# A change to a kernel

A Trainium2 kernel in raw Bass. Each change is traced through the code before it is run; then its result is given, and at the end why.

## The inputs

From the reference program:

~~~python
D_MODEL = 1024
BATCH = 1
SEQ = 1024
DEPTH = 2
N_MIXERS = 2
PLE_DIM = 256
CONV_DIM = D_MODEL
CONV_WIDTH = 31
HEAD_DIM = 64
HEADS_PER_GROUP = 8
DILATION_GROUPS = ((128, 1), (512, 4), (2048, 16))
N_GROUPS = len(DILATION_GROUPS)
QKV_DIM = N_GROUPS * HEADS_PER_GROUP * HEAD_DIM
ATTN_OUT_DIM = HEADS_PER_GROUP * HEAD_DIM
BLOCK = 128
ROPE_THETA = 500000.0
ROT_DIM = HEAD_DIM // 4
EPS = 1e-6
NEG_INF = -1e30
N_CONV_LAYERS = (DEPTH + 1) // 2
N_ATTN_LAYERS = DEPTH // 2
OUT_SCALE = (2.0 * DEPTH) ** -0.5
PLE_SCALE = 0.5
DEPTH_2 = 1
GRID_W = 64
NA_HEADS = 8
NA_HEAD_DIM = 64
NA_WIDTH = NA_HEADS * NA_HEAD_DIM
NA_ROWS = 8
NA_COLS = 16
RET_HEADS = 4
RET_QK_DIM = 64
RET_V_DIM = 2 * RET_QK_DIM
RET_QK_WIDTH = RET_HEADS * RET_QK_DIM
RET_V_WIDTH = RET_HEADS * RET_V_DIM
RET_CHUNK = 128
ROPE_BASE = 10000.0
MIX_WIDTH = NA_WIDTH + RET_V_WIDTH
IN_WIDTH = 3 * NA_WIDTH + 2 * RET_QK_WIDTH + 2 * RET_V_WIDTH
D_FF = 4 * D_MODEL
NEG = -1e30
F32 = jnp.float32
def setup_inputs(seed=0):
    out = dict(first_inputs(seed))
    for name, value in second_inputs(seed + 1).items():
        if name != "x":
            out[name + "_2"] = value
    return out
def setup_inputs(seed=0):
    import zlib
    import numpy as np
    out = dict(_drawn_inputs(seed))
    spreads = {}
    factors = {'norm_g': 8.0,
     'conv_dw_b': 6.37,
     'conv_ln_g': 8.0,
     'conv_ln_b': 8.0,
     'attn_q_norm': 8.0,
     'attn_k_norm': 8.0,
     'ple_norm_g': 64.0,
     'na_rpb_2': 200.0,
     'ret_norm_gain_2': 51.17,
     'norm_mix_2': 10.303,
     'norm_mlp_2': 51.744,
     'norm_final_2': 19.182}
    for name, (base, spread) in spreads.items():
        noise = np.random.default_rng([zlib.crc32(name.encode()), seed]).standard_normal(out[name].shape)
        drawn = base * np.exp(spread * noise) if base else spread * noise
        out[name] = __import__('jax').numpy.asarray(drawn.astype(out[name].dtype))
    for name, factor in factors.items():
        out[name] = (out[name] * factor).astype(out[name].dtype)
    return out
~~~

## The kernel

This version passes the check below. Parts that the changes do not touch are left out, as marked.

~~~python
from collections import defaultdict
from contextlib import ExitStack, contextmanager
import concourse.bass as bass
from concourse import mybir
F32 = mybir.dt.float32
F32R = mybir.dt.float32r
I32 = mybir.dt.int32
ALU = mybir.AluOpType
ACT = mybir.ActivationFunctionType
AX = mybir.AxisListType
P = 128
D = 1024
T = 1024
KT = D // P
HALF = 512
PLE_K = 2
CONV_W = 31
PAD = CONV_W - 1
HD = 64
ROT_HALF = HD // 8
PAIRS = 4
GROUPS = 3
BLOCKS = T // P
GRID_W = 64
# ... lines 25 to 29 left out
SCALE = HD**-0.5
# ... lines 31 to 37 left out
POOL_TAPS = 11
# ... lines 39 to 52 left out
NA_KEYS = [(0, 4, False), (0, 4, False), (0, 5, True), (1, 5, True), (2, 5, True), (3, 5, True),
# ... lines 54 to 58 left out
class Tally:
# ... lines 60 to 63 left out
        self.ab = 0
    def now(self, name, back=0):
        at = self.base[name] - back
        for i, per in self.loops:
            at = i * per.get(name, 0) + at
        return at
    def next(self, name, n=1):
        self.base[name] += n
        return self.now(name)
    @contextmanager
    def loop(self, eng, count, **per):
        start = dict(self.base)
        with eng.Fori(0, count) as i:
            self.loops.append((i, per))
            yield i
            self.loops.pop()
        found = {k: v - start.get(k, 0) for k, v in self.base.items() if v != start.get(k, 0)}
        assert found == per, f"one pass raises {found}"
        for k, v in per.items():
            self.base[k] = start.get(k, 0) + count * v
class Region:
    def __init__(self, nc, *spans):
        self.nc, self.spans = nc, [list(s) for s in spans]
    def take(self, name, shape, dt=F32):
# ... lines 88 to 90 left out
        for span in self.spans:
            if span[1] - span[0] >= n:
                at = span[0]
# ... lines 94 to 97 left out
def build(nc, x, p, positions, vecs, dw, w, wp, rpb, decay, masks, na_masks, rot, mats, diffs, stats_dram, out,
          stop=99):
    with ExitStack() as ctx:
# ... lines 101 to 105 left out
        S = Semaphores()
# ... lines 107 to 116 left out
        HA = split_pair("HA", HA0, KT)
# ... lines 118 to 159 left out
        qT, kT, vT, q_in, k_in, cosT, sinT = (
# ... lines 161 to 167 left out
        mask = ra.take("mask", [P, 3 * P])
        st = ra.take("st", [P, GROUPS, BLOCKS, 2, 2])
# ... lines 170 to 173 left out
        sc = [at_q.take(f"sc{i}", [P, 2, 2 * P]) for i in range(2)]
# ... lines 175 to 201 left out
        AB = [ctx.enter_context(nc.psum_tensor(f"ps_{n}", [P, T], F32)) for n in "AB"]
# ... lines 203 to 205 left out
        UNITS = [(h, b) for h in range(2) for b in range(BLOCKS)]
# ... lines 207 to 227 left out
        def _(sp):
            n = Tally()
            def weight_pair(t):
                for q in range(2):
                    sp.wait_ge(S[f"w_ready{q}"], n.now(f"w_ready{q}"))
                    n.next(f"w_ready{q}")
                    sp.dma_start(w_raw[q][:, :, :], w[t + q]).then_inc(S[f"w_loaded{q}"], 16)
            for q in range(2):
                sp.sem_inc(S[f"w_ready{q}"], 1)
# ... lines 237 to 247 left out
            if stop == 2:
# ... lines 249 to 251 left out
                sp.wait_ge(S["stored"], 16 * PAIRS)
# ... lines 253 to 271 left out
        def _(pool):
# ... lines 273 to 275 left out
            def split_lo(q):
                pool.wait_ge(S["w_rounded"], n.next("w_rounded"))
                pool.tensor_tensor(w_lo[q][:, :, :], w_raw[q][:, :, :], w_hi[q][:, :, :].bitcast(F32),
                                   ALU.subtract).then_inc(S[f"w_ready{q}"], 1)
            def split_weights(q):
                pool.wait_ge(S[f"w_loaded{q}"], n.next(f"w_loaded{q}", 16))
                pool.wait_ge(S[f"lin_done{q}"], n.next(f"lin_done{q}"))
# ... lines 283 to 287 left out
            def add_taps(u, part, first=False):
                for j in range(ADD_ENDS[part], ADD_ENDS[part + 1]):
                    if j == 0:
                        pool.wait_ge(S["tap_product"], n.next("tap_product"))
                        if not first:
                            pool.wait_ge(S["y_ready"], n.now("y_ready"))
                            n.next("y_ready")
                    pool.wait_ge(S["tap_product"], n.next("tap_product"))
                    if j > 0:
                        pool.wait_ge(S["pool_tap"], n.now("pool_tap"))
                    pool.tensor_tensor(accp[u][:, :], (tap_out[0] if j == 0 else accp[u])[:, :],
                                       tap_out[(j + 1) % 2][:, :], ALU.add).then_inc(S["pool_tap"], 1)
# ... lines 300 to 322 left out
            with n.loop(pool, (N_USE - W_TILES["conv_in"]) // 2 - 1, w_loaded0=16, w_loaded1=16, lin_done0=1,
                        lin_done1=1, w_rounded=2):
# ... lines 325 to 331 left out
        def _(pe):
            n = Tally()
            def take_ab():
                b = n.ab
                n.ab ^= 1
                pe.wait_ge(S[f"ab_free{b}"], n.now(f"ab_free{b}"))
                n.next(f"ab_free{b}")
                return b
            def take_cd():
                b = n.cd
                n.cd ^= 1
                pe.wait_ge(S[f"cd_free{b}"], n.now(f"cd_free{b}"))
                n.next(f"cd_free{b}")
                return b
            def products(b, q, h, ks, w0=0, first=True, last=True):
                hi, lo = h
                for k in ks:
                    for step, (wt, act) in enumerate(((w_hi[q], hi), (w_hi[q], lo), (w_lo[q], hi))):
                        for c in range(2):
                            cols = slice(c * HALF, (c + 1) * HALF)
                            op = pe.matmul(AB[b][:, cols], wt[:, w0 + k, :], act[:, k, cols],
                                           start=(first and k == ks[0] and step == 0),
                                           stop=(last and k == ks[-1] and step == 2))
                return op
            def linear(q, h, pre=None):
                pe.wait_ge(S[f"w_ready{q}"], n.next(f"w_ready{q}"))
                b = take_ab()
                for k in range(KT):
                    if pre:
                        pre(k)
                    op = products(b, q, h, [k], first=(k == 0), last=(k == KT - 1))
                op.then_inc(S[f"lin_done{q}"], 1)
                return b
            def column_sums(src, m, b, first=True, last=True):
                for c in range(2):
                    cols = slice(c * HALF, (c + 1) * HALF)
                    op = pe.matmul(CD[b][:, cols], m[:, :], src[:, cols], start=first, stop=last)
# ... lines 369 to 372 left out
            def opening(q, h):
                split = n.base["h_ready"]
                linear(q, h, pre=lambda k: pe.wait_ge(S["h_ready"], split + k + 1))
                n.next("h_ready", KT)
                norm_stats()
            for b in range(2):
                pe.sem_inc(S[f"ab_free{b}"], 1)
            pe.wait_ge(S["ones_loaded"], 16)
            opening(0, HA)
            for t in range(1, 5):
                linear(t % 2, HA)
            with n.loop(pe, KT // 2 - 1, w_ready0=3, w_ready1=3, ab_free0=3, ab_free1=3):
                for t in range(6):
                    linear((t + 1) % 2, HA)
            linear(1, HA)
# ... lines 388 to 398 left out
            linear(0, HA, pre=z_ready)
            linear(1, HA)
            with n.loop(pe, KT // 2 - 1, w_ready0=1, w_ready1=1, ab_free0=1, ab_free1=1):
                for t in range(2):
                    linear(t, HA)
            def gated_side(h, p_sb):
                def side_tile(t):
                    pe.wait_ge(S[f"wp_loaded{t}"], n.next(f"wp_loaded{t}", 16))
                    b = take_ab()
                    for k in range(PLE_K):
                        for c in range(2):
                            cols = slice(c * HALF, (c + 1) * HALF)
                            op = pe.matmul(AB[b][:, cols], wp_sb[t][:, k, :], p_sb[k][:, cols],
                                           start=(k == 0), stop=(k == PLE_K - 1))
                    op.then_inc(S["side_done"], 1)
                opening(0, h)
# ... lines 415 to 417 left out
                linear(1, h)
                side_tile(1)
                with n.loop(pe, KT // 2 - 1, w_ready0=1, w_ready1=1, ab_free0=2, ab_free1=2, wp_loaded0=16,
                            wp_loaded1=16):
                    for t in range(2):
                        linear(t, h)
# ... lines 424 to 429 left out
            def scores(u, keys, q, k):
                h, bq = UNITS[u]
                k0, nk = keys(bq)
                b = take_ab()
                rows = slice(HD * h, HD * h + HD)
                for c in range(0, nk, 4):
                    cn = min(4, nk - c)
                    op = pe.matmul(AB[b][:, c * P:(c + cn) * P], q[rows, bq * P:(bq + 1) * P],
                                   k[rows, (k0 + c) * P:(k0 + c + cn) * P], start=True, stop=True)
# ... lines 439 to 444 left out
            def values(u, b, keys, t, v):
                h, bq = UNITS[u]
                k0, nk = keys(bq)
                pe.wait_ge(S["turned_copied"], n.next("turned_copied"))
                for c in range(nk):
                    op = pe.matmul(CD[b][:, OC:T], t[u % 2][:, c * P:(c + 1) * P],
                                   v[:, k0 + c, HD * h:HD * h + HD], start=(c == 0), stop=(c == nk - 1))
                op.then_inc(S["unit_done"], 1)
            def attention(keys, q, k, v_t, s, t, v):
                slots = {}
                for u in range(len(UNITS) + 2):
                    if u < len(UNITS):
                        scores(u, keys, q, k)
                    if u == 1:
                        turn(lambda c: v_t[:, c * P:(c + 1) * P], BLOCKS)[1].then_inc(S["v_turned"], 1)
                    if 1 <= u <= len(UNITS):
                        pe.wait_ge(S["probs_ready"], n.next("probs_ready"))
                        _, nk = keys(UNITS[u - 1][1])
                        slots[u - 1], op = turn(lambda c: s[(u - 1) % 2][:, c * P:(c + 1) * P], nk)
# ... lines 464 to 478 stand in the diff
                        turn(lambda c: vT[:, c * P:(c + 1) * P], BLOCKS)[1].then_inc(S["v_turned"], 1)
                    if 1 <= u <= BLOCKS:
                        pe.wait_ge(S["probs_ready"], n.next("probs_ready"))
                        nk, s = attn_keys(g, u - 1)[1], sc[(u - 1) % 2]
                        slots[u - 1], op = turn(lambda c: s[:, c // nk, c % nk * P:(c % nk + 1) * P], 2 * nk)
                        op.then_inc(S["turned"], 1)
                    if u >= 2:
                        k0, nk, _ = attn_keys(g, u - 2)
                        pe.wait_ge(S["turned_copied"], n.next("turned_copied"))
                        for h in range(2):
                            for c in range(nk):
                                at = (h * nk + c) * P
                                op = pe.matmul(CD[slots[u - 2]][:, T - P + HD * h:T - P + HD * h + HD],
# ... lines 492 to 497 stand in the diff
            def linear_around(q, at, middle):
                pe.wait_ge(S[f"w_ready{q}"], n.next(f"w_ready{q}"))
                b = take_ab()
# ... lines 501 to 511 stand in the diff
                pe.wait_ge(S["O_scaled"], n.next("O_scaled"))
                b = take_cd()
                for c in range(2):
                    half = CD[b][:, c * HALF:(c + 1) * HALF]
                    todo = [(0, 4 * c + i, half[:, i * P:(i + 1) * P], ident[:, :]) for i in range(4)]
                    todo += [(1, 2 * r + c, half.rearrange("p (t r) -> p r t", r=4)[:, r, :], ident[:, :])
                             for r in range(4)]
                    todo += [(2, r // 2, half.rearrange("p (t r) -> p r t", r=16)[:, r, :],
                              ident[:, (r % 2) * HD + c * 32:(r % 2) * HD + c * 32 + 32]) for r in range(16)]
                    for i, (g, blk, dst, sel) in enumerate(todo):
                        op = pe.matmul(dst, O[:, g, blk, :], sel, start=(i == 0), stop=(i == len(todo) - 1),
                                       skip_group_check=True)
# ... lines 524 to 543 stand in the diff
                return
            def ys_ready(k):
                pe.wait_ge(S["ys_ready"], k + 1)
            def out_half(t, half, pre=None):
                if half == 0:
                    pe.wait_ge(S[f"w_ready{t}"], n.next(f"w_ready{t}"))
                b = take_ab()
                for k in range(PAIRS):
                    if pre:
                        pre(k)
                    op = products(b, t, YS, [k], w0=half * PAIRS, first=(k == 0), last=(k == PAIRS - 1))
                op.then_inc(S["half_done"] if half == 0 else S[f"lin_done{t}"], 1)
# ... lines 556 to 562 left out
            gated_side(HA, p_b)
# ... lines 564 to 567 left out
            with n.loop(pe, PAIRS // 2, w_ready0=3, w_ready1=3, ab_free0=19, ab_free1=19, cd_free0=18, cd_free1=18,
# ... lines 569 to 573 left out
                for t in range(2):
                    linear(t, HB)
                    linear(t ^ 1, HB)
                    if t == 1:
                        turn_out()
                    linear(t, HB)
                    attention(lambda bq: NA_KEYS[bq][:2], nqT, nkT, nvT, nsc, npt, nV)
                turn_out()
            with n.loop(pe, RET_HEADS // 2, w_ready0=3, w_ready1=3, ab_free0=11, ab_free1=11, cd_free0=5, cd_free1=5,
                        rqk_ready=1, r_sq_ready=2):
                def evacuated(b):
                    pe.wait_ge(S[f"ab_free{b}"], n.now(f"ab_free{b}"))
                bq = linear(0, HB)
                bk = linear(1, HB)
# ... lines 588 to 591 left out
                bv = linear(0, HB)
                linear(1, HB)
# ... lines 594 to 596 left out
                v_copied = n.now(f"cd_free{turned}")
                pe.wait_ge(S["rqk_ready"], n.next("rqk_ready"))
                for h in range(2):
                    rows = slice(HD * h, HD * h + HD)
                    slots = []
                    for jt in range(BLOCKS + 1):
                        if jt < BLOCKS:
                            b = take_ab()
                            slots.append(b)
                            for c in range(2):
                                cols = slice(c * HALF, (c + 1) * HALF)
                                op = pe.matmul(AB[b][:, cols], rkT[rows, jt * P:(jt + 1) * P], rqT[rows, cols],
# ... lines 609 to 613 left out
                        if jt >= 1:
                            evacuated(slots[jt - 1])
                            for c in range(2):
                                cols = slice(c * HALF, (c + 1) * HALF)
# ... lines 618 to 620 left out
                    if h == 0:
                        bv = linear(0, HB)
                    pe.wait_ge(S[f"cd_free{out_b}"], n.now(f"cd_free{out_b}"))
                    column_sums(r_m1, ones, take_cd()).then_inc(S["r_sum"], 1)
                    if h == 0:
                        linear(1, HB)
# ... lines 627 to 629 left out
                        v_copied = n.now(f"cd_free{turned}")
# ... lines 631 to 636 left out
            linear(0, HB, pre=mix_ready)
            linear(1, HB)
            with n.loop(pe, KT // 2 - 1, w_ready0=1, w_ready1=1, ab_free0=1, ab_free1=1):
                for t in range(2):
                    linear(t, HB)
            if stop < 6:
                return
            def down():
                def u_ready(k):
                    pe.wait_ge(S["u_ready"], n.next("u_ready"))
                linear(0, HB, pre=u_ready)
                for t in range(1, KT):
                    linear(t % 2, HB)
            opening(0, HA)
            for t in range(1, KT):
                linear(t % 2, HA)
            down()
            with n.loop(pe, FF_CHUNKS - 1, w_ready0=8, w_ready1=8, ab_free0=8, ab_free1=8, u_ready=KT):
                for t in range(KT):
                    linear(t % 2, HA)
# ... lines 657 to 659 left out
        def _(act):
# ... lines 661 to 664 left out
            def after(name):
                act.wait_ge(S[name], n.next(name))
            def pass_ab(count=1):
                for _ in range(count):
                    n.next(f"ab_free{n.ab}")
                    n.ab ^= 1
            def after_ab():
                b = n.ab
                n.ab ^= 1
                act.wait_ge(S[f"ab_free{b}"], n.next(f"ab_free{b}"))
# ... lines 675 to 679 left out
            def inverse_root(dst, b, scale, done):
                act.activation(dst, CD[b][:, :], ACT.Ln, scale=scale, bias=eps[:, :]).then_inc(S[f"cd_free{b}"], 1)
                act.wait_ge(S[f"cd_free{b}"], n.now(f"cd_free{b}"))
# ... lines 683 to 687 left out
            def absorb(gain, hi, xs):
                settle()
                act.activation(hi, xs, ACT.Identity, scale=gain).then_inc(S["hi_ready"], 1)
                act.wait_ge(S["ssum_added"], n.now("ssum_added"))
# ... lines 692 to 694 left out
            def round_weights(q, first=False):
                act.wait_ge(S[f"w_loaded{q}"], n.next(f"w_loaded{q}", 16))
                if not first:
                    act.wait_ge(S[f"lin_done{q}"], n.next(f"lin_done{q}"))
# ... lines 699 to 702 left out
            for k in range(KT):
                act.wait_ge(S[f"x_loaded{k}"], 16)
                absorb(col("norm0", k), HA[0][:, k, :], X[:, k, :])
                if k in (1, 3):
                    round_weights(k // 2, first=True)
# ... lines 708 to 711 left out
            def tap_products(u, c, part):
                if part == 0:
                    act.wait_ge(S["glu_ready"], n.next("glu_ready"))
                    act.wait_ge(S["tap_product"], n.now("tap_product"))
# ... lines 716 to 719 left out
                for j in range(TAP_ENDS[part], TAP_ENDS[part + 1]):
                    at = CONV_W - POOL_TAPS + j
                    if j != 1:
                        sums = 0 if j == 0 else max(j - 2, 1)
                        act.wait_ge(S["pool_tap"], n.now("pool_tap") + sums)
                    act.activation(tap_out[j % 2][:, :], ypad[u][:, at:at + T], ACT.Identity,
                                   scale=act_dw[:, at:at + 1]).then_inc(S["tap_product"], 1)
# ... lines 727 to 729 left out
            def sigmoid():
                pass_ab()
                after_ab()
                act.activation(sig[:, :], sig[:, :], ACT.Sigmoid).then_inc(S["sig_ready"], 1)
            def gate(c):
                after_ab()
# ... lines 736 to 751 left out
            with n.loop(act, KT // 2 - 1, ab_free0=3, ab_free1=3, w_loaded0=48, w_loaded1=48, lin_done0=3,
                        lin_done1=3, glu_ready=2, act_dw_ready=2, pool_tap=2 * (POOL_TAPS - 1),
# ... lines 754 to 774 left out
            for k in range(KT + 1):
# ... lines 776 to 779 left out
                if k >= 1:
                    after("ln_gated")
                    act.copy(HA[0][:, k - 1, :], Y[:, k - 1, :]).then_inc(S["z_hi"], 1)
            def absorb_sum(name, h):
                with n.loop(act, KT // 2, ab_free0=1, ab_free1=1, ssum_added=2) as i:
                    for t in range(2):
                        after_ab()
                        absorb(dcol(name, i * 2 + t), h[0][:, i * 2 + t, :], X[:, i * 2 + t, :])
            absorb_sum("ple0", HB)
            def gated_side(layer, name, h, p_sb):
# ... lines 790 to 794 left out
                def side_pass(i, last):
                    for t in range(2):
                        m = i * 2 + t
                        after_ab()
# ... lines 799 to 802 left out
                        if not last:
                            act.dma_start(wp_sb[t][:, :, :], wp[layer, m + 2]).then_inc(S[f"wp_loaded{t}"], 16)
                with n.loop(act, KT // 2 - 1, ab_free0=2, ab_free1=2, x_new=2, ssum_added=2) as i:
# ... lines 806 to 809 left out
            gated_side(0, "norm1", HA, p_a)
# ... lines 811 to 815 left out
            act.dma_start(mask[:, :], masks).then_inc(S["mask_loaded"], 16)
            def attention(keys, s, t, v, stats):
                def probabilities(u):
                    h, bq = UNITS[u]
                    nk = keys(bq)[1]
                    after_ab()
                    act.activation(s[u % 2][:, 0:nk * P], s[u % 2][:, 0:nk * P], ACT.Exp, scale=-1.0,
# ... lines 823 to 828 left out
                for u in range(len(UNITS)):
                    nk = keys(UNITS[u][1])[1]
                    after("turned")
                    b, _ = next_cd()
                    if u >= 2:
                        after("unit_done")
                    act.copy(t[u % 2][:, 0:nk * P], CD[b][:, 0:nk * P]).then_inc(S["turned_copied"], 1)
                    if u + 2 < len(UNITS):
                        probabilities(u + 2)
                after("unit_done")
                after("unit_done")
# ... lines 840 to 846 stand in the diff
                                            accum_out=st[:, g, u, h, 1:2])
                    op.then_inc(S["probs_ready"], 1)
                probabilities(0)
                probabilities(1)
                after("v_turned")
                b, free = next_cd()
                act.copy(V[:, :, :].rearrange("p b d -> p (b d)"), CD[b][:, :]).then_inc(free, 1)
                for u in range(BLOCKS):
                    nk = attn_keys(g, u)[1]
                    after("turned")
                    b, _ = next_cd()
                    if u >= 2:
                        after("unit_done")
                    act.copy(pt[u % 2][:, 0:2 * nk * P], CD[b][:, 0:2 * nk * P]).then_inc(S["turned_copied"], 1)
                    if u + 2 < BLOCKS:
                        probabilities(u + 2)
                after("unit_done")
                after("unit_done")
# ... lines 865 to 868 left out
            def roots(between=None):
                for name, src, root, dst in (("q", q_in, q_root, qT), ("k", k_in, k_root, kT)):
                    after_ab()
# ... lines 872 to 875 left out
                    for at in (0, HD):
                        for d, e in ((0, ROT_HALF), (ROT_HALF, 0)):
                            act.dma_start(dst[at + d:at + d + ROT_HALF, :], src[at + e:at + e + ROT_HALF, :]) \
# ... lines 879 to 881 left out
                    inverse_root(root[:, :], b, 1.0 / HD, name + "_root_ready")
# ... lines 883 to 885 left out
            def pair(j, last):
                def load_stats(g):
                    act.wait_ge(S["stats_stored"], n.now("stats_stored"))
                    for own in range(GROUPS):
# ... lines 890 to 892 left out
                for g in range(GROUPS):
# ... lines 894 to 896 left out
                    dilated(g)
                    act.wait_ge(S["probs_ready"], n.next("probs_ready", BLOCKS))
                    for src, dst in stats_moves(st[:, g], g, g):
                        act.dma_start(dst, src).then_inc(S["stats_stored"], 16)
                        n.next("stats_stored", 16)
                load_stats(GROUPS - 1)
                after_ab()
                settle()
                act.activation(y_at[:, j, :], y_at[:, j, :], ACT.Silu).then_inc(S["gate_silu"], 1)
                after("shift_ready")
                act.activation(cw[:, 0, :], cw[:, 0, :], ACT.Exp).then_inc(S["share_ready"], 1)
                if not last:
# ... lines 909 to 916 stand in the diff
            pair(PAIRS - 1, last=True)
            if stop < 3:
                return
            b = n.cd ^ 1
            act.wait_ge(S[f"cd_free{b}"], n.now(f"cd_free{b}"))
            for k in range(PAIRS):
                act.copy(YS[0][:, k, :], y_at[:, k, :]).then_inc(S["ys_hi"], 1)
            absorb_sum("ple1", HA)
# ... lines 925 to 929 left out
            def load_bias(pair):
                for h in range(2):
                    for d0, count, at in ((1, NA_ALL, 0), (3, NA_INNER, NA_ALL)):
                        for par in (1, 0):
# ... lines 934 to 936 left out
                            act.dma_start(bias[h][par * GRID_W:(par + 1) * GRID_W, at:at + count, :], src) \
                                .then_inc(S["bias_loaded"], 16)
            n.next("combined", PAIRS)
            with n.loop(act, PAIRS // 2, ab_free0=19, ab_free1=19, cd_free0=18, cd_free1=18, v_turned=2,
# ... lines 941 to 954 left out
            act.wait_ge(free, n.now(f"cd_free{b}"))
# ... lines 956 to 963 left out
            with n.loop(act, RET_HEADS // 2, ab_free0=11, ab_free1=11, cd_free0=5, cd_free1=5, v_turned=2,
# ... lines 965 to 967 left out
                def gate(h):
                    pass_ab()
                    after_ab()
                    g = mix[:, i * 2 + h + PAIRS, :]
# ... lines 972 to 980 left out
                def head_out():
# ... lines 982 to 984 left out
                    act.activation(r_m1[:, :], CD[b][:, :], ACT.Identity, scale=SCALE).then_inc(free, 1)
                def squares():
                    b, free = next_cd()
                    act.wait_ge(free, n.now(f"cd_free{b}"))
# ... lines 989 to 1012 left out
            for k in range(KT):
                if k >= PAIRS:
                    act.wait_ge(S["r_out"], k - PAIRS + 1)
                act.copy(HB[0][:, k, :], mix[:, k, :]).then_inc(S["mix_hi"], 1)
            absorb_sum("mlp", HA)
# ... lines 1018 to 1020 left out
            def up():
                for t in range(KT):
                    after_ab()
                    act.wait_ge(S["u_ready"], n.now("u_ready"))
# ... lines 1025 to 1028 left out
            with n.loop(act, FF_CHUNKS - 1, ab_free0=8, ab_free1=8, u_sq=KT, u_ready=KT):
# ... lines 1030 to 1032 left out
            act.wait_ge(S["u_ready"], n.now("u_ready"))
            for k in range(KT):
                after_ab()
# ... lines 1036 to 1044 left out
        def _(dve):
            n = Tally()
            def after(name, count=1):
                dve.wait_ge(S[name], n.next(name, count))
            def next_ab():
                b = n.ab
                n.ab ^= 1
                n.next(f"ab_free{b}")
                return b, S[f"ab_free{b}"]
# ... lines 1054 to 1064 left out
            def absorb(gain, h, k, xs):
# ... lines 1066 to 1069 left out
                dve.wait_ge(S["ssum_added"], n.now("ssum_added"))
                dve.tensor_tensor(ssum[:, :], ssum[:, :], sq[:, :], ALU.add).then_inc(S["ssum_added"], 1)
# ... lines 1072 to 1096 left out
            def taps(u, c, part):
                for j in range(ENDS[part], ENDS[part + 1]):
                    tap, win = dw_col(c, j), ypad[u][:, j:j + T]
                    acc = (Y[:, c, :], acc1[:, :])[j % 2]
                    dve.wait_ge(S["dve_tap"], n.now("dve_tap", 1))
                    if j == 0:
                        op = dve.tensor_scalar(acc, win, tap, dcol("dw_b", c), ALU.mult, ALU.add)
                    elif j == 1:
                        op = dve.tensor_scalar(acc, win, tap, None, ALU.mult)
                    else:
                        op = dve.scalar_tensor_tensor(acc, win, tap, acc, ALU.mult, ALU.add)
                    op.then_inc(S["dve_tap"], 1)
                    n.next("dve_tap")
                if part == 2:
                    dve.wait_ge(S["dve_tap"], n.now("dve_tap"))
                    dve.tensor_tensor(Y[:, c, :], Y[:, c, :], acc1[:, :], ALU.add).then_inc(S["dve_tap"], 1)
                    dve.wait_ge(S["dve_tap"], n.next("dve_tap"))
            def add_others(u, c):
                after("pool_tap", POOL_TAPS - 1)
                dve.tensor_tensor(Y[:, c, :], Y[:, c, :], accp[u][:, :], ALU.add).then_inc(S["y_ready"], 1)
                dve.wait_ge(S["y_ready"], n.next("y_ready"))
            def gated_values(u, q, between=lambda: None):
                b = evacuate(ypad[u][:, PAD:], q)
                dve.wait_ge(S[f"ab_free{b}"], n.now(f"ab_free{b}"))
# ... lines 1121 to 1127 left out
            def conv_pass(c, u, first=False):
                taps(u ^ 1, c - 1, 0)
                if not first:
                    after("tap_product", POOL_TAPS)
                def between():
                    if not first:
# ... lines 1134 to 1143 left out
            conv_pass(1, 1, first=True)
            with n.loop(dve, KT // 2 - 1, ab_free0=3, ab_free1=3, lin_done0=3, lin_done1=3, sig_ready=2, glu_ready=2,
# ... lines 1146 to 1156 left out
            dve.wait_ge(free, n.now(f"cd_free{b}"))
# ... lines 1158 to 1171 left out
            def absorb_sum(name, h, halves=False):
                clear_sum()
                per = dict(half_done=1, lin_done0=1) if halves else dict(lin_done0=1, lin_done1=1)
                def one(m, done):
                    after(done)
                    b, free = next_ab()
                    dve.tensor_tensor(X[:, m, :], X[:, m, :], AB[b][:, :], ALU.add).then_inc(free, 1)
                    dve.wait_ge(free, n.now(f"ab_free{b}"))
                    absorb(dcol(name, m), h, m, X[:, m, :])
                if halves:
                    for m in range(KT):
                        one(m, "half_done" if m % 2 == 0 else f"lin_done{(m // 2) % 2}")
                else:
                    with n.loop(dve, KT // 2, ab_free0=1, ab_free1=1, hi_ready=2, sq_ready=2, ssum_added=2,
                                **per) as i:
                        for t in range(2):
                            one(i * 2 + t, f"lin_done{t}")
            absorb_sum("ple0", HB)
            def gated_side(name, h):
# ... lines 1191 to 1193 left out
                with n.loop(dve, KT // 2, ab_free0=2, ab_free1=2, hi_ready=2, sq_ready=2, ssum_added=2, lin_done0=1,
                            lin_done1=1, side_gate=2, side_done=2, x_new=2) as i:
                    for t in range(2):
# ... lines 1197 to 1200 left out
                        b, free = next_ab()
                        dve.tensor_tensor(ta[:, :], AB[b][:, :], ta[:, :], ALU.mult).then_inc(free, 1)
                        dve.wait_ge(free, n.now(f"ab_free{b}"))
                        dve.tensor_tensor(X[:, m, :], X[:, m, :], ta[:, :], ALU.add).then_inc(S["x_new"], 1)
# ... lines 1205 to 1208 left out
            gated_side("norm1", HA)
# ... lines 1210 to 1213 left out
            def attention(keys, s, bias_of, out_of, stats):
                def softmax_input(u):
                    h, bq = UNITS[u]
                    nk = keys(bq)[1]
# ... lines 1218 to 1220 left out
                    b, free = next_ab()
                    settle()
                    dve.tensor_tensor_reduce(s[u % 2][:, 0:nk * P], AB[b][:, 0:nk * P], bias_of(h, bq), -SCALE,
                                             3e38, ALU.add, ALU.min, stats(h, bq, 0)).then_inc(free, 1)
                softmax_input(0)
                softmax_input(1)
                next_cd()
                for u in range(len(UNITS)):
                    if u + 2 < len(UNITS):
                        softmax_input(u + 2)
                    after("unit_done")
                    b, free = next_cd()
# ... lines 1233 to 1250 stand in the diff
                for u in range(BLOCKS):
                    if u + 2 < BLOCKS:
                        softmax_input(u + 2)
                    after("unit_done")
                    b, free = next_cd()
                    dve.tensor_copy(O[:, g, u, :], CD[b][:, T - P:T]).then_inc(free, 1)
                after("turned", 2)
            def rope(name, src, root, dst, g):
# ... lines 1259 to 1262 left out
                step(dve.tensor_tensor(src[:, :], src[:, :], dst[:, :], ALU.add))
# ... lines 1264 to 1266 left out
            def angles():
# ... lines 1268 to 1270 left out
                step(dve.tensor_scalar(turns[:, :], turn_of[:, :], INV_TWO_PI, ROUND, ALU.mult, ALU.add))
                step(dve.tensor_scalar(turns[:, :], turns[:, :], ROUND, None, ALU.subtract))
                for part in TWO_PI_PARTS:
                    step(dve.scalar_tensor_tensor(turn_of[:, :], turns[:, :], -part, turn_of[:, :], ALU.mult, ALU.add))
                dve.tensor_scalar(turn_of[:, :], turn_of[:, :], PI, -PI, ALU.min, ALU.max).then_inc(S["angle_ready"], 1)
            def rotary_tables():
                after("half_sin")
                step(dve.tensor_tensor(cosT[:, :], cosT[:, :], cosT[:, :], ALU.mult))
                step(dve.tensor_scalar(cosT[:, :], cosT[:, :], -2.0, 1.0, ALU.mult, ALU.add))
                after("sin_ready")
                dve.wait_ge(S["mask_loaded"], 16)
            def qkv(q, g, first=False):
                evacuate(q_in[:, :], q)
                if first:
                    angles()
                evacuate(k_in[:, :], q ^ 1)
                if first:
                    rotary_tables()
                step(rope("q", q_in, q_root, qT, g))
                rope("k", k_in, k_root, kT, g).then_inc(S["qk_ready"], 1)
                after(f"lin_done{q}")
                b, free = next_ab()
                dve.tensor_tensor(grouped(g, vT), by_residue(g, AB[b]), by_residue(g, rstd), ALU.mult) \
                    .then_inc(free, 1)
            def pair(j, last):
                for g in range(GROUPS):
                    if g > 0:
                        qkv(g % 2, g)
                    dilated(g)
# ... lines 1300 to 1302 left out
                least = cw[:, 1, 0:48].rearrange("p (l b) -> p l b", l=GROUPS)
                e = cw[:, 0, :].rearrange("p (l g b) -> p l g b", l=GROUPS, g=GROUPS)
                ed = cw[:, 2, :].rearrange("p (l g b) -> p l g b", l=GROUPS, g=GROUPS)
                step(dve.tensor_reduce(least, neg.rearrange("p l g b -> p l b g"), AX.X, ALU.min))
                for l in range(GROUPS):
                    op = dve.tensor_tensor(e[:, l], least[:, l].unsqueeze(1).to_broadcast([P, GROUPS, 16]),
                                           neg[:, l], ALU.subtract)
                    if l < GROUPS - 1:
# ... lines 1311 to 1313 left out
                for l in range(GROUPS):
                    step(dve.tensor_tensor(ed[:, l], e[:, l], den[:, l], ALU.mult))
                step(dve.tensor_reduce(least, ed.rearrange("p l g b -> p l b g"), AX.X, ALU.add))
                step(dve.reciprocal(least, least))
                for l in range(GROUPS):
                    step(dve.tensor_tensor(least[:, l], least[:, l], e[:, l, l], ALU.mult))
                for l in range(GROUPS):
                    o = O[:, l].rearrange("p b (h d) -> p (b h) d", h=2)
                    op = dve.tensor_tensor(o, o, least[:, l].unsqueeze(2).to_broadcast([P, 16, HD]), ALU.mult)
                    if l < GROUPS - 1:
                        step(op)
                op.then_inc(S["O_scaled"], 1)
                if not last:
                    qkv(0, 0)
                after("combined")
                after("gate_silu")
                b, free = next_cd()
                dve.tensor_tensor(y_at[:, j, :], CD[b][:, :], y_at[:, j, :], ALU.mult).then_inc(free, 1)
                dve.wait_ge(free, n.now(f"cd_free{b}"))
# ... lines 1333 to 1339 stand in the diff
            pair(PAIRS - 1, last=True)
            if stop < 3:
                dve.memset(ssum[:,0:1], 0.0).then_inc(S["dbg"],1)
                return
            for k in range(PAIRS):
                dve.wait_ge(S["ys_hi"], k + 1)
                dve.tensor_tensor(YS[1][:, k, :], y_at[:, k, :], YS[0][:, k, :].bitcast(F32),
                                  ALU.subtract).then_inc(S["ys_ready"], 1)
            absorb_sum("ple1", HA, halves=True)
# ... lines 1349 to 1354 left out
            with n.loop(dve, PAIRS // 2, ab_free0=19, ab_free1=19, cd_free0=18, cd_free1=18, lin_done0=3, lin_done1=3,
                        bias_loaded=256, dve_step=6, scores_done=32, turned=32, unit_done=32):
                q = 0
                for _ in range(2):
# ... lines 1359 to 1361 left out
                    for h in range(2):
                        step(dve.scalar_tensor_tensor(bias[h][:, :, :], bias[h][:, :, :], 1.0 / SCALE,
                                                      na_mask[:, :, :], ALU.mult, ALU.add))
                    evacuate(nvT[:, :], q)
                    q ^= 1
                    def bias_of(h, bq):
                        k0, nk, inner = NA_KEYS[bq]
                        r0 = NA_ALL if inner else 2 * (k0 - bq) + 6
                        return bias[h][:, r0:r0 + 2 * nk, :].rearrange("p r c -> p (r c)")
                    attention(lambda bq: NA_KEYS[bq][:2], nsc, bias_of, lambda h, bq: nO[:, bq, h, :],
                              lambda h, bq, w: nst[:, h, w, bq:bq + 1])
                    for b in range(2):
                        dve.wait_ge(S[f"cd_free{b}"], n.now(f"cd_free{b}"))
                    step(dve.reciprocal(nst[:, :, 1, :], nst[:, :, 1, :]))
                    scale = nst[:, :, 1, :].rearrange("p h b -> p b h").unsqueeze(3)
                    dve.tensor_tensor(nO[:, :, :, :], nO[:, :, :, :], scale.to_broadcast([P, BLOCKS, 2, HD]),
                                      ALU.mult).then_inc(S["nO_scaled"], 1)
                    next_cd()
            for b in range(2):
                dve.wait_ge(S[f"cd_free{b}"], n.now(f"cd_free{b}"))
# ... lines 1382 to 1384 left out
            with n.loop(dve, RET_HEADS // 2, ab_free0=11, ab_free1=11, cd_free0=5, cd_free1=5, lin_done0=3,
                        lin_done1=3, rq_swapped=1, rk_swapped=1, dve_step=9, diffs_loaded=32, decay_ready=2,
# ... lines 1387 to 1389 left out
                for name, t in (("rq_swapped", rqT), ("rk_swapped", rkT)):
# ... lines 1391 to 1394 left out
                    dve.wait_ge(free, n.now(f"cd_free{b}"))
                    op = dve.tensor_tensor(t[:, :], t[:, :], r_m1[:, :], ALU.add)
# ... lines 1397 to 1406 left out
                def less_mean():
                    after("r_sum")
                    b, free = next_cd()
                    dve.scalar_tensor_tensor(r_m1[:, :], CD[b][:, :], -1.0 / P, r_m1[:, :], ALU.mult,
                                             ALU.add).then_inc(free, 1)
                def finish(h):
# ... lines 1413 to 1415 left out
                    gate = mix[:, i * 2 + h + PAIRS, :]
# ... lines 1417 to 1419 left out
                def decayed(h):
                    after("decay_ready")
                    for jt in range(BLOCKS):
# ... lines 1423 to 1425 left out
                        b, free = next_ab()
                        at = (BLOCKS - 1 - jt) * P
                        dve.tensor_tensor(sd[:, jt % 2, :], AB[b][:, :], decay_t[:, at:at + T],
# ... lines 1429 to 1435 left out
                evacuate(mix[:, i * 2 + PAIRS, :], 1)
# ... lines 1437 to 1441 left out
                evacuate(mix[:, i * 2 + 1 + PAIRS, :], 1)
# ... lines 1443 to 1454 left out
            absorb_sum("mlp", HA)
# ... lines 1456 to 1459 left out
            def up():
                for t in range(KT):
                    after(f"lin_done{t % 2}")
                    b, free = next_ab()
                    dve.scalar_tensor_tensor(ta[:, :], AB[b][:, :], 0.0, rstd[:, :], ALU.max,
# ... lines 1465 to 1468 left out
            def down(t):
                after(f"lin_done{t % 2}")
                b, free = next_ab()
                dve.tensor_tensor(X[:, t, :], X[:, t, :], AB[b][:, :], ALU.add).then_inc(free, 1)
            with n.loop(dve, FF_CHUNKS - 1, ab_free0=8, ab_free1=8, lin_done0=8, lin_done1=8, u_hi=KT):
# ... lines 1474 to 1478 left out
            for t in range(KT + 1):
                if t < KT:
                    down(t)
                if t >= 1:
                    after("sq_ready")
                    dve.wait_ge(S["ssum_added"], n.now("ssum_added"))
                    dve.tensor_tensor(ssum[:, :], ssum[:, :], (sq, ta)[(t - 1) % 2][:, :],
                                      ALU.add).then_inc(S["ssum_added"], 1)
# ... lines 1487 to 1492 left out
def _tables():
# ... lines 1494 to 1500 left out
    row, c = i // GRID_W, i % GRID_W
    first = np.clip(c - 8, 0, GRID_W - 16)
    k = np.arange(GRID_W)
    seen = (k[None, :] >= first[:, None]) & (k[None, :] < first[:, None] + 16)
    rows = np.arange(-4, 6)
# ... lines 1506 to 1591 left out
~~~

## The check

Each version is built for the chip and then run in the instruction-level simulator with its race detector on. The run must end, and the outputs must be finite and agree with the reference within bounds. A version can fail by a data race, a semaphore race, a deadlock, NaN or inf, wrong values, a read of memory that it has not written, or a refusal by the build. The simulator fills memory that was never written with NaN and refuses most reads of bytes that still belong to an earlier tile.

## Change 1, to the kernel above

~~~diff
--- before.py
+++ after.py
@@ -464,15 +464,25 @@
                         op.then_inc(S["turned"], 1)
                     if u >= 2:
                         values(u - 2, slots[u - 2], keys, t, v)
-            def dilated(g):
+            def dilated(g, q):
                 slots = {}
+                pe.wait_ge(S[f"w_ready{q}"], n.next(f"w_ready{q}"))
+                tile = take_ab()
+                other = tile ^ 1
                 for u in range(BLOCKS + 2):
                     if u < BLOCKS:
+                        op = products(tile, q, HA, [u], first=(u == 0), last=(u == KT - 1))
+                        if u == KT - 1:
+                            op.then_inc(S[f"lin_done{q}"], 1)
+                        if u == 0:
+                            pe.wait_ge(S["qk_ready"], n.next("qk_ready"))
+                            pe.wait_ge(S[f"ab_free{other}"], n.now(f"ab_free{other}"))
+                        else:
+                            pe.wait_ge(S["scores_out"], n.next("scores_out"))
                         k0, nk, _ = attn_keys(g, u)
-                        b = take_ab()
                         for h in range(2):
-                            rows = slice(HD * h, HD * h + HD)
-                            op = pe.matmul(AB[b][:, h * HALF:h * HALF + nk * P], qT[rows, u * P:(u + 1) * P],
+                            rows, at = slice(HD * h, HD * h + HD), h * HALF
+                            op = pe.matmul(AB[other][:, at:at + nk * P], qT[rows, u * P:(u + 1) * P],
                                            kT[rows, k0 * P:(k0 + nk) * P], start=True, stop=True)
                         op.then_inc(S["scores_done"], 1)
                     if u == 1:
@@ -492,6 +502,7 @@
                                                pt[u % 2][:, at:at + P], V[:, k0 + c, HD * h:HD * h + HD],
                                                start=(c == 0), stop=(c == nk - 1))
                         op.then_inc(S["unit_done"], 1)
+                n.next("scores_out")
             def head_squares(name):
                 pe.wait_ge(S[name + "_sq"], n.next(name + "_sq"))
                 column_sums(tmp, head_ones, take_cd()).then_inc(S[name + "_sum"], 1)
@@ -501,11 +512,7 @@
                 products(b, q, HA, range(at), last=False)
                 middle()
                 products(b, q, HA, range(at, KT), first=False).then_inc(S[f"lin_done{q}"], 1)
-            def qkv(q, first=False):
-                if first:
-                    opening(q, HA)
-                else:
-                    linear(q, HA)
+            def kv(q):
                 linear_around(q ^ 1, KT // 2, lambda: head_squares("q"))
                 linear_around(q, 3, lambda: head_squares("k"))
             def combine():
@@ -524,20 +531,20 @@
                 op.then_inc(S["combined"], 1)
             def pair(last):
                 for g in range(GROUPS):
-                    if g > 0:
-                        qkv(g % 2)
-                    pe.wait_ge(S["qk_ready"], n.next("qk_ready"))
-                    dilated(g)
-                linear(1, HA)
+                    dilated(g, (g + 1) % 2)
+                    if g < GROUPS - 1:
+                        kv((g + 1) % 2)
                 if not last:
-                    qkv(0)
+                    linear(0, HA)
+                    kv(0)
                 combine()
             for name in ("head_ones_loaded", "perm_loaded", "ident_loaded"):
                 pe.wait_ge(S[name], 16)
-            qkv(0, first=True)
-            with n.loop(pe, PAIRS - 1, w_ready0=5, w_ready1=5, ab_free0=17, ab_free1=17, cd_free0=17, cd_free1=17,
+            opening(0, HA)
+            kv(0)
+            with n.loop(pe, PAIRS - 1, w_ready0=5, w_ready1=5, ab_free0=5, ab_free1=5, cd_free0=17, cd_free1=17,
                         q_sq=3, k_sq=3, qk_ready=3, probs_ready=24, turned_copied=24,
-                        O_scaled=1):
+                        scores_out=24, O_scaled=1):
                 pair(last=False)
             pair(last=True)
             if stop < 3:
@@ -840,7 +847,7 @@
             def dilated(g):
                 def probabilities(u):
                     nk = attn_keys(g, u)[1]
-                    after_ab()
+                    after("scores_out")
                     for h in range(2):
                         s = sc[u % 2][:, h, 0:nk * P]
                         op = act.activation(s, s, ACT.Exp, scale=-1.0, bias=st[:, g, u, h, 0:1],
@@ -909,8 +916,8 @@
                     roots()
                 next_cd()
             roots(sines)
-            with n.loop(act, PAIRS - 1, ab_free0=17, ab_free1=17, cd_free0=17, cd_free1=17, q_sum=3, k_sum=3,
-                        q_gained=3, k_gained=3,
+            with n.loop(act, PAIRS - 1, ab_free0=5, ab_free1=5, cd_free0=17, cd_free1=17, q_sum=3, k_sum=3,
+                        q_gained=3, k_gained=3, scores_out=24,
                         v_turned=3, turned=24, unit_done=24, probs_ready=24, stats_stored=80, stats_seen=240,
                         shift_ready=1) as j:
                 pair(j, last=False)
@@ -1233,18 +1240,19 @@
                     dve.tensor_copy(out_of(*UNITS[u]), CD[b][:, OC:T]).then_inc(free, 1)
                 after("turned", 2)
             def dilated(g):
+                other = n.ab ^ 1
                 def softmax_input(u):
                     _, nk, m = attn_keys(g, u)
                     after("scores_done")
                     if u >= 2:
                         after("turned")
-                    b, free = next_ab()
                     settle()
                     for h in range(2):
                         op = dve.tensor_tensor_reduce(sc[u % 2][:, h, 0:nk * P],
-                                                      AB[b][:, h * HALF:h * HALF + nk * P], mask[:, m:m + nk * P],
-                                                      -SCALE, 3e38, ALU.add, ALU.min, st[:, g, u, h, 0:1])
-                    op.then_inc(free, 1)
+                                                      AB[other][:, h * HALF:h * HALF + nk * P],
+                                                      mask[:, m:m + nk * P], -SCALE, 3e38, ALU.add, ALU.min,
+                                                      st[:, g, u, h, 0:1])
+                    op.then_inc(S["scores_out"], 1)
                 softmax_input(0)
                 softmax_input(1)
                 next_cd()
@@ -1333,7 +1341,7 @@
             for dst in (qT, kT):
                 step(dve.memset(dst[:, :], 0.0))
             qkv(0, 0, first=True)
-            with n.loop(dve, PAIRS - 1, ab_free0=17, ab_free1=17, cd_free0=17, cd_free1=17, lin_done0=5, lin_done1=5,
+            with n.loop(dve, PAIRS - 1, ab_free0=5, ab_free1=5, cd_free0=17, cd_free1=17, lin_done0=5, lin_done1=5,
                         q_swapped=192, k_swapped=192, q_root_ready=3, k_root_ready=3, dve_step=34, scores_done=24,
                         turned=24, unit_done=24, stats_seen=240, share_ready=1, gate_silu=1, combined=1) as j:
                 pair(j, last=False)
~~~

### Trace

1. The diff, hunk by hunk.
   - PE `dilated(g, q)`: takes one AB tile for a linear with weight slot `q`, one k slice per `u`. Scores go to the fixed pair `AB[other]`, gated by `qk_ready`, `ab_free{other}` and new `scores_out`.
   - PE tail of `dilated`: one extra `n.next("scores_out")`.
   - PE `qkv` becomes `kv`, without the q linear.
   - PE `pair`: new order; `opening` is hoisted; loop counts are ab_free 5/5 and scores_out 24.
   - ACT `probabilities`: waits `scores_out` instead of `after_ab`; loop counts change.
   - DVE `dilated`: reads `AB[other]`, raises `scores_out`, makes no `next_ab`; loop counts become 5/5.

2. Weight order. Before, the slots ran `qkv(0)` = 0,1,0; g=1: 1,0,1; g=2: 0,1,0; gate 1; next pair 0,1,0. Now: `opening(0)`, `kv(0)` = 1,0; `dilated(0,1)`; `kv(1)` = 0,1; `dilated(1,0)`; `kv(0)` = 1,0; `dilated(2,1)` is the gate; then `linear(0)`, `kv(0)` = 1,0. The sequence is the same. DVE's `qkv(g % 2, g)` expects slot 1 for g=1 and 0 for g=2, which match. The `lin_done` totals per pass remain 5 and 5.

3. Loop counts on PE, since `loop` asserts `found == per`. w_ready0: `kv(1)`, `dilated(1,0)`, `kv(0)`, `linear(0)`, `kv(0)` = 5. w_ready1: `dilated(0,1)`, `kv(1)`, `kv(0)`, `dilated(2,1)`, `kv(0)` = 5. AB takes: 3 + 6 + 1 = 10, alternating, so 5 each. `scores_out`: seven nexts at u=1..7 plus the tail, 8 per group, 24. `qk_ready` 3; `q_sq` and `k_sq` 3. All agree.

4. Counts on ACT and DVE. ACT makes eight `after("scores_out")` per group, 24. The old eight `after_ab` per group were four per slot, 12 per slot over three groups: 17-12=5, which agrees. DVE drops the same 24 `next_ab`, 17 to 5, and does not wait on `scores_out`, so that name is rightly absent from its dict. The last pair takes 7 tiles instead of 31, both odd, so later slot parity is unchanged on all three engines.

5. Do PE and DVE mean the same pair by `other`? Let q,k,v of g=0 occupy slots a, a^1, a. PE enters `dilated(0)` with n.ab = a^1: tile = a^1, other = a. DVE enters after three `next_ab`, with n.ab = a^1, so `other = n.ab ^ 1` = a. In group 1, PE has made three more takes (tile, two in `kv`) and DVE three more evacuations, so both see n.ab = a, other = a^1. In group 2, both see a^1 again. A pass makes ten toggles and restores parity. Agreed.

6. Is v still in `AB[other]` when the first scores land? `take_ab` waits `now` and then advances, so after v's take `n.now(f"ab_free{other}")` is the value of v's release. DVE raises that on the op writing `grouped(g, vT)`. The u=0 wait therefore protects the bank and also makes vT valid for the turn at u=1, which previously hung on the second score take. The tile pair a^1 held k; its own `take_ab` waits for k's evacuation.

7. Could scores u overwrite unread scores u-1? At u=1 PE waits for 1, at u=7 for 7; the increment rides on the h=1 reduce, as the old `free` increment did. The h=0 read is earlier on VectorE, whose queue the Trainium skill calls strict FIFO; a start-order claim alone would not prove completion, but ops pass through one pipeline and the next starts when the prior drains. The operand banks and increments are those of the earlier form.

8. What protects scores 7 when the next take is `other`? `kv` or `linear(0)` takes that slot and waits only for v's old release, which is already met. The suspicion is that PE writes the bank while DVE reads scores 7. At u=8, however, PE waits for the eighth `probs_ready`; ACT raises it after its eighth `after("scores_out")`, which follows DVE's read. That wait precedes `kv` in PE's stream. It closes, including in group 2 and in the last pair, and covers the next group's u=0 as well.

9. PSUM accumulation. Each AB tensor is [128,1024] fp32, 4 KiB, two banks. `products(tile, ..., [u])` has start only at u=0, step 0, for each half, and stop at u=7. Scores start groups in the two other banks, with h=0 at bank 0 and h=1 at bank 1 (`at = h * HALF`). The skill's PSUM page makes a `first_mm` clear the output's 2 KiB bank only, so the partial sums in tile survive. The two row tiles of the scores write different banks. Turns and values use CD. DVE reads `other` while PE writes tile: different banks, hence no collision.

10. `lin_done` now fires at u=7, before scores 7, turns 6 and 7, and values 5 to 7. Who relied on it as the end of attention? DVE reaches `qkv` only after eight `after("unit_done")`, so q_in, qT, kT and vT are rewritten after PE's last read. ACT also takes eight `unit_done` in `dilated` before going on, so V, pt and its DMAs into qT/kT are safe. The Pool uses `lin_done` only to replace w tiles, and the increment is on the last w_lo product; the scores bind a new `op` afterwards. Safe.

11. Deadlock. PE u=1 needs softmax(0); u=2 needs softmax(1); u=3 needs softmax(2), which needs `turned` 1 from PE u=1. u=4 needs softmax(3): `unit_done` 1 and `turned` 2, both from PE u=2. In general u=k needs unit k-4 and turn k-3, both issued by u=k-2; u=7 needs unit 3 and turn 4, from u=5. ACT's `probabilities(1)` needs scores 1, issued before PE waits for probs 0. `w_ready{q}` before u=0 needs that slot's preceding `lin_done`, already issued. The take of k's slot needs DVE's `evacuate(k_in)`, which no later PE step feeds. No cycle.

12. HA was read by the gate linear after all groups before, and now no later than that. No allocation grows; one semaphore is added, and its total cannot be formed from the printed lines. The matmul and reduce operands keep their old types and shapes.

13. The accounting, slots and lifetimes all close. The riskiest access is the first linear after `dilated` writing `AB[other]` over scores 7, closed by `pe.wait_ge(S["probs_ready"], n.next("probs_ready"))` at u=8. The forecast is a pass, with small doubt from hidden lines.

Verdict before the run: it passes the check (chance of passing: 90 in 100).

### Result

The version passed the check.

## Why change 1 passed

A near version failed with a data race:

~~~text
PsumBankConflict: PSUM bank conflict (core 0): PE WRITE(ps_A) and the earlier PE WRITE(ps_A) both use PSUM bank 0, partitions 0-31, and nothing orders them: the earlier instruction is PE instruction #2145 and engine PE is only synchronized with PE instructions through #2138. PSUM collision: two Tensor Engine matmuls from different row tiles (stationary operands at SBUF partitions 0 and 64, tiling mode 64x128) write the same PSUM bank quadrant (partitions 0-127 and 0-127) without ordering. The PE array runs different row tiles of one tiling mode concurrently; on trn2 this is NRT error 1004 (PSUM_COLLISION) at 4 or more fp32 columns per matmul and silently wrong sums at 1-2 columns.
[cut]
~~~

From that version to this one:

~~~diff
--- before.py
+++ after.py
@@ -478,7 +478,9 @@
                             pe.wait_ge(S["qk_ready"], n.next("qk_ready"))
                             pe.wait_ge(S[f"ab_free{other}"], n.now(f"ab_free{other}"))
+                        else:
+                            pe.wait_ge(S["scores_out"], n.next("scores_out"))
                         k0, nk, _ = attn_keys(g, u)
                         for h in range(2):
-                            rows, at = slice(HD * h, HD * h + HD), (u % 2) * HALF + h * nk * P
+                            rows, at = slice(HD * h, HD * h + HD), h * HALF
                             op = pe.matmul(AB[other][:, at:at + nk * P], qT[rows, u * P:(u + 1) * P],
                                            kT[rows, k0 * P:(k0 + nk) * P], start=True, stop=True)
@@ -501,4 +503,5 @@
                                                start=(c == 0), stop=(c == nk - 1))
                         op.then_inc(S["unit_done"], 1)
+                n.next("scores_out")
             def head_squares(name):
                 pe.wait_ge(S[name + "_sq"], n.next(name + "_sq"))
@@ -542,5 +545,5 @@
             with n.loop(pe, PAIRS - 1, w_ready0=5, w_ready1=5, ab_free0=5, ab_free1=5, cd_free0=17, cd_free1=17,
                         q_sq=3, k_sq=3, qk_ready=3, probs_ready=24, turned_copied=24,
-                        O_scaled=1):
+                        scores_out=24, O_scaled=1):
                 pair(last=False)
             pair(last=True)
@@ -1246,6 +1249,6 @@
                     settle()
                     for h in range(2):
-                        at = (u % 2) * HALF + h * nk * P
-                        op = dve.tensor_tensor_reduce(sc[u % 2][:, h, 0:nk * P], AB[other][:, at:at + nk * P],
+                        op = dve.tensor_tensor_reduce(sc[u % 2][:, h, 0:nk * P],
+                                                      AB[other][:, h * HALF:h * HALF + nk * P],
                                                       mask[:, m:m + nk * P], -SCALE, 3e38, ALU.add, ALU.min,
                                                       st[:, g, u, h, 0:1])
~~~

The rule comes from the message and also from the skill's PSUM page: two matmuls from different row tiles of one tiling mode must not write one PSUM bank quadrant unordered. The scores are such a pair. `rows = slice(HD * h, HD * h + HD)` starts at partition 0 for h=0 and 64 for h=1, and no wait stands between them.

What keeps them apart is `at = h * HALF`. HALF is 512 fp32 columns, 2 KiB, so head 0 writes the first bank of `AB[other]` and head 1 the second. The kernel before the change was protected by the same offset, in `AB[b][:, h * HALF:h * HALF + nk * P]`.

The near version used `(u % 2) * HALF + h * nk * P`, which put both heads of a unit in one bank. Its message names row tiles 0 and 64, mode 64x128, ps_A, bank 0; likely the two heads of an even unit. DVE read the same offsets.

With one bank per head, every unit reuses both banks. The added `pe.wait_ge(S["scores_out"], n.next("scores_out"))` then holds unit u until DVE has reduced unit u-1, and the eighth `probs_ready` covers unit 7 before the next linear. A version with `h * HALF` but without that wait is not run.

On a chip. No chip run of this version is shown, and a pass in the simulator leaves that open.

The trace in hindsight. The forecast was right. Step 9 decided it: h=0 in one bank, h=1 in the other, "The two row tiles of the scores write different banks." Steps 7 and 8 close the reuse of those banks.

Step 7 is false in "The operand banks and increments are those of the earlier form": earlier scores alternated between both AB tensors, four banks, and raised `free`; now they use the two banks of `AB[other]` and raise `scores_out`. Its clause "the next starts when the prior drains" is too broad as well, since a VectorE op that is not held can start earlier. Its conclusion stands on the waits at u=1 to u=7 and on VectorE's in-order queue.

The recounts hold: 10 takes, 24 `scores_out`, 7 against 31 tiles in the last pair. Steps 4 and 10 lean partly on left-out ACT and Pool lines; the pass settles those only for the simulator.

To carry over. When score matmuls of two heads at SBUF partitions 0 and 64 are moved within PSUM, check that the two heads never share a bank without a wait between them; then check that each reuse of a bank waits for its reader.
